# Reordering the opening phase (adaLN pieces, first norm, weight splits, first V/decay/K projections), with a later start for the side rides and a longer pause in the dt stage

A Trainium2 kernel in Tile, reviewed for correctness before it was run.

## The reference

~~~python
import jax
import jax.numpy as jnp
from jax import lax
import numpy as np
D_MODEL = 2048
BATCH = 1
SEQ = 256
DEPTH = 1
GRID_W = 64
CTX_LEN = 256
EPS = 1e-6
N_MOD = 6
GLA_HEADS = 4
GLA_DK = D_MODEL // 2
GLA_DV = D_MODEL
GLA_HK = GLA_DK // GLA_HEADS
GLA_HV = GLA_DV // GLA_HEADS
GLA_RANK = 16
GLA_NORMALIZER = 16.0
GLA_CHUNK = 64
SSD_DI = 2 * D_MODEL
SSD_HEADDIM = 64
SSD_HEADS = SSD_DI // SSD_HEADDIM
SSD_GROUPS = 8
SSD_HPG = SSD_HEADS // SSD_GROUPS
SSD_STATE = 128
SSD_CONV = 3
SSD_CHUNK = 128
SSD_CONV_CH = SSD_DI + 2 * SSD_GROUPS * SSD_STATE
PEER_HEADS = 8
PEER_NKEYS = 128
PEER_EXPERTS = PEER_NKEYS * PEER_NKEYS
PEER_DKEY = 256
PEER_TOPK = 16
PEER_BLOCK = 128
IN_SIZES = (GLA_DK, GLA_DK, GLA_DV, GLA_DV, GLA_RANK, GLA_RANK,
            SSD_DI, SSD_CONV_CH, SSD_HEADS, SSD_HEADS, 2 * D_MODEL)
IN_COLS = sum(IN_SIZES)
IN_SPLITS = [int(s) for s in np.cumsum(IN_SIZES)[:-1]]
kernel_name = 'hybrid_gla_ssd_peer_prefix_block'
def rmsnorm(x, w):
    xf = x.astype(jnp.float32)
    y = xf * lax.rsqrt(jnp.mean(xf * xf, axis=-1, keepdims=True) + EPS)
    return (y * w.astype(jnp.float32)).astype(x.dtype)
def modulate(h, shift, scale):
    return h * (1.0 + scale) + shift
def _chunks(t, size):
    b, l = t.shape[:2]
    return jnp.moveaxis(t.reshape(b, l // size, size, *t.shape[2:]), 1, 0)
def _unchunk(t):
    t = jnp.moveaxis(t, 0, 1)
    return t.reshape(t.shape[0], t.shape[1] * t.shape[2], *t.shape[3:])
def _flip(t):
    return jnp.flip(t, axis=1)
def gla_scan(q, k, v, g, s0):
    mask = jnp.tril(jnp.ones((GLA_CHUNK, GLA_CHUNK), dtype=bool))
    def step(s, inp):
        qc, kc, vc, gc = inp
        b = jnp.cumsum(gc, axis=1)
        b_last = b[:, -1]
        qd = qc * jnp.exp(b)
        kd = kc * jnp.exp(-b)
        a = jnp.where(mask, jnp.einsum('bihk,bjhk->bhij', qd, kd), 0.0)
        o = jnp.einsum('bhij,bjhv->bihv', a, vc) + jnp.einsum('bihk,bhkv->bihv', qd, s)
        kt = kc * jnp.exp(b_last[:, None] - b)
        s = s * jnp.exp(b_last)[..., None] + jnp.einsum('bjhk,bjhv->bhkv', kt, vc)
        return s, o
    s, o = lax.scan(step, s0, (_chunks(q, GLA_CHUNK), _chunks(k, GLA_CHUNK),
                               _chunks(v, GLA_CHUNK), _chunks(g, GLA_CHUNK)))
    return _unchunk(o), s
def ssd_scan(xs, dt, a, bm, cm, s0):
    mask = jnp.tril(jnp.ones((SSD_CHUNK, SSD_CHUNK), dtype=bool))
    def step(s, inp):
        xc, dtc, bc, cc = inp
        cum = jnp.cumsum(dtc * a, axis=1)
        cum_t = jnp.moveaxis(cum, 1, -1)
        seg = cum_t[..., :, None] - cum_t[..., None, :]
        decay = jnp.exp(jnp.where(mask, seg, -jnp.inf))
        cb = jnp.einsum('bign,bjgn->bgij', cc, bc)
        xdt = xc * dtc[..., None]
        y = jnp.einsum('bghij,bjghp->bighp', cb[:, :, None] * decay, xdt)
        y = y + jnp.einsum('bign,bghnp->bighp', cc, s) * jnp.exp(cum)[..., None]
        c_last = cum[:, -1]
        w = jnp.exp(c_last[:, None] - cum)[..., None] * xdt
        s = s * jnp.exp(c_last)[..., None, None] + jnp.einsum('bjgn,bjghp->bghnp', bc, w)
        return s, y
    s, y = lax.scan(step, s0, (_chunks(xs, SSD_CHUNK), _chunks(dt, SSD_CHUNK),
                               _chunks(bm, SSD_CHUNK), _chunks(cm, SSD_CHUNK)))
    return _unchunk(y), s
def dwconv2d(t, rows, w, b):
    bn, l, ch = t.shape
    img = t.reshape(bn, rows, l // rows, ch)
    y = lax.conv_general_dilated(
        img, w.reshape(SSD_CONV, SSD_CONV, 1, ch).astype(t.dtype), (1, 1), 'SAME',
        dimension_numbers=('NHWC', 'HWIO', 'NHWC'), feature_group_count=ch)
    return y.reshape(bn, l, ch) + b
def branch_core(h, rows, p, init):
    bn, l, _ = h.shape
    f32 = jnp.float32
    (q, k, v, r, lr_f, lr_b, z, xbc, dt_f, dt_b, gl) = jnp.split(h @ p['w_in'], IN_SPLITS, axis=-1)
    qh = q.reshape(bn, l, GLA_HEADS, GLA_HK).astype(f32) * GLA_HK ** -0.5
    kh = k.reshape(bn, l, GLA_HEADS, GLA_HK).astype(f32)
    vh = v.reshape(bn, l, GLA_HEADS, GLA_HV).astype(f32)
    def log_decay(lr, w2, b2):
        logit = (lr @ w2 + b2).astype(f32)
        return (jax.nn.log_sigmoid(logit) / GLA_NORMALIZER).reshape(bn, l, GLA_HEADS, GLA_HK)
    g_f = log_decay(lr_f, p['w_lr2_f'], p['b_lr_f'])
    g_b = log_decay(lr_b, p['w_lr2_b'], p['b_lr_b'])
    xbc = jax.nn.silu(dwconv2d(xbc, rows, p['conv_w'], p['conv_b']))
    xs, bm, cm = jnp.split(xbc, [SSD_DI, SSD_DI + SSD_GROUPS * SSD_STATE], axis=-1)
    xs = xs.reshape(bn, l, SSD_GROUPS, SSD_HPG, SSD_HEADDIM).astype(f32)
    bm = bm.reshape(bn, l, SSD_GROUPS, SSD_STATE).astype(f32)
    cm = cm.reshape(bn, l, SSD_GROUPS, SSD_STATE).astype(f32)
    def dt_act(dt, bias):
        return jax.nn.softplus((dt + bias).astype(f32)).reshape(bn, l, SSD_GROUPS, SSD_HPG)
    dtf = dt_act(dt_f, p['dt_bias_f'])
    dtb = dt_act(dt_b, p['dt_bias_b'])
    a_f = -jnp.exp(p['a_log_f'].astype(f32)).reshape(SSD_GROUPS, SSD_HPG)
    a_b = -jnp.exp(p['a_log_b'].astype(f32)).reshape(SSD_GROUPS, SSD_HPG)
    if init is None:
        zg = jnp.zeros((bn, GLA_HEADS, GLA_HK, GLA_HV), f32)
        zs = jnp.zeros((bn, SSD_GROUPS, SSD_HPG, SSD_STATE, SSD_HEADDIM), f32)
        init = (zg, zg, zs, zs)
    s_gf, s_gb, s_sf, s_sb = init
    o_f, s_gf = gla_scan(qh, kh, vh, g_f, s_gf)
    o_b, s_gb = gla_scan(_flip(qh), _flip(kh), _flip(vh), _flip(g_b), s_gb)
    o_gla = o_f + _flip(o_b)
    y_f, s_sf = ssd_scan(xs, dtf, a_f, bm, cm, s_sf)
    y_b, s_sb = ssd_scan(_flip(xs), _flip(dtb), a_b, _flip(bm), _flip(cm), s_sb)
    d = p['d_skip'].astype(f32).reshape(SSD_GROUPS, SSD_HPG)[..., None]
    y_ssd = y_f + _flip(y_b) + d * xs
    return (o_gla, r, y_ssd, z, gl), (s_gf, s_gb, s_sf, s_sb)
def branch_out(pieces, p):
    o_gla, r, y_ssd, z, gl = pieces
    bn, l = r.shape[:2]
    dtype = r.dtype
    f32 = jnp.float32
    o = o_gla * lax.rsqrt(jnp.mean(o_gla * o_gla, axis=-1, keepdims=True) + EPS)
    o = (o * p['gla_norm_w'].astype(f32)).reshape(bn, l, GLA_DV) * jax.nn.silu(r.astype(f32))
    y_a = o.astype(dtype) @ p['w_gla_out']
    y = y_ssd.reshape(bn, l, SSD_DI) * jax.nn.silu(z.astype(f32))
    y = y.reshape(bn, l, SSD_GROUPS, SSD_DI // SSD_GROUPS)
    y = y * lax.rsqrt(jnp.mean(y * y, axis=-1, keepdims=True) + EPS)
    y = y.reshape(bn, l, SSD_DI) * p['ssd_norm_w'].astype(f32)
    y_b = y.astype(dtype) @ p['w_ssd_out']
    ga, gb = jnp.split(jax.nn.sigmoid(gl + p['b_gate']), 2, axis=-1)
    return (ga * y_a + gb * y_b) @ p['w_o']
def peer(h, w_q, sub_keys, u, v):
    bn, l, d = h.shape
    t = h.reshape(-1, d)
    n_tok = t.shape[0]
    q = (t @ w_q).astype(jnp.float32).reshape(n_tok, PEER_HEADS, 2, PEER_DKEY // 2)
    s = jnp.einsum('thpd,hpkd->thpk', q, sub_keys.astype(jnp.float32))
    sv, si = lax.top_k(s, PEER_TOPK)
    cand = sv[:, :, 0, :, None] + sv[:, :, 1, None, :]
    cv, ci = lax.top_k(cand.reshape(n_tok, PEER_HEADS, PEER_TOPK * PEER_TOPK), PEER_TOPK)
    i1 = jnp.take_along_axis(si[:, :, 0], ci // PEER_TOPK, axis=-1)
    i2 = jnp.take_along_axis(si[:, :, 1], ci % PEER_TOPK, axis=-1)
    idx = i1 * PEER_NKEYS + i2
    gate = jax.nn.softmax(cv, axis=-1)
    nb = n_tok // PEER_BLOCK
    def block(args):
        tb, ib, gb = args
        ue = jnp.take(u, ib, axis=0)
        act = jax.nn.gelu(jnp.einsum('td,thkd->thk', tb, ue).astype(jnp.float32), approximate=False)
        ve = jnp.take(v, ib, axis=0)
        return jnp.einsum('thk,thkd->td', (act * gb).astype(tb.dtype), ve)
    y = lax.map(block, (t.reshape(nb, PEER_BLOCK, d),
                        idx.reshape(nb, PEER_BLOCK, PEER_HEADS, PEER_TOPK),
                        gate.reshape(nb, PEER_BLOCK, PEER_HEADS, PEER_TOPK)))
    return y.reshape(bn, l, d)
def setup_inputs(seed: int = 0) -> dict:
    key = jax.random.key(seed)
    ks = iter(jax.random.split(key, 40))
    f32 = jnp.float32
    def nrm(shape, scale):
        return jax.random.normal(next(ks), shape, f32) * scale
    def dt_bias(shape):
        dt = jnp.exp(jax.random.uniform(next(ks), shape, f32, float(np.log(1e-3)), float(np.log(1e-1))))
        return dt + jnp.log(-jnp.expm1(-dt))
    def a_log(shape):
        return jnp.log(jax.random.uniform(next(ks), shape, f32, 1.0, 16.0))
    D = D_MODEL
    return {
        'x': nrm((BATCH, SEQ, D), 1.0),
        'c': nrm((BATCH, D), 1.0),
        'ctx': nrm((BATCH, CTX_LEN, D), 1.0),
        'c_ctx': nrm((D,), 1.0),
        'w_ada': nrm((DEPTH, D, N_MOD * D), 0.5 * D ** -0.5),
        'b_ada': nrm((DEPTH, N_MOD * D), 0.01),
        'norm1_w': 1.0 + nrm((DEPTH, D), 0.01),
        'w_in': nrm((DEPTH, D, IN_COLS), D ** -0.5),
        'b_gate': nrm((DEPTH, 2 * D), 0.01),
        'w_lr2_f': nrm((DEPTH, GLA_RANK, GLA_DK), GLA_RANK ** -0.5),
        'b_lr_f': nrm((DEPTH, GLA_DK), 0.01),
        'w_lr2_b': nrm((DEPTH, GLA_RANK, GLA_DK), GLA_RANK ** -0.5),
        'b_lr_b': nrm((DEPTH, GLA_DK), 0.01),
        'gla_norm_w': 1.0 + nrm((DEPTH, GLA_HV), 0.01),
        'w_gla_out': nrm((DEPTH, GLA_DV, D), GLA_DV ** -0.5),
        'conv_w': nrm((DEPTH, SSD_CONV, SSD_CONV, SSD_CONV_CH), 1.0 / SSD_CONV),
        'conv_b': nrm((DEPTH, SSD_CONV_CH), 0.01),
        'a_log_f': a_log((DEPTH, SSD_HEADS)),
        'a_log_b': a_log((DEPTH, SSD_HEADS)),
        'dt_bias_f': dt_bias((DEPTH, SSD_HEADS)),
        'dt_bias_b': dt_bias((DEPTH, SSD_HEADS)),
        'd_skip': 1.0 + nrm((DEPTH, SSD_HEADS), 0.01),
        'ssd_norm_w': 1.0 + nrm((DEPTH, SSD_DI), 0.01),
        'w_ssd_out': nrm((DEPTH, SSD_DI, D), SSD_DI ** -0.5),
        'w_o': nrm((DEPTH, D, D), D ** -0.5),
        'norm2_w': 1.0 + nrm((DEPTH, D), 0.01),
        'peer_wq': nrm((DEPTH, D, PEER_HEADS * PEER_DKEY), D ** -0.5),
        'peer_keys': nrm((DEPTH, PEER_HEADS, 2, PEER_NKEYS, PEER_DKEY // 2), (PEER_DKEY // 2) ** -0.5),
        'peer_u': nrm((DEPTH, PEER_EXPERTS, D), D ** -0.5),
        'peer_v': nrm((DEPTH, PEER_EXPERTS, D), PEER_HEADS ** -0.5),
        'final_norm_w': 1.0 + nrm((D,), 0.01),
    }
def reference(x, c, ctx, c_ctx, w_ada, b_ada, norm1_w, w_in, b_gate, w_lr2_f, b_lr_f,
              w_lr2_b, b_lr_b, gla_norm_w, w_gla_out, conv_w, conv_b, a_log_f, a_log_b,
              dt_bias_f, dt_bias_b, d_skip, ssd_norm_w, w_ssd_out, w_o, norm2_w,
              peer_wq, peer_keys, peer_u, peer_v, final_norm_w):
    rows = x.shape[1] // GRID_W
    for layer in range(DEPTH):
        p = {
            'w_in': w_in[layer], 'b_gate': b_gate[layer],
            'w_lr2_f': w_lr2_f[layer], 'b_lr_f': b_lr_f[layer],
            'w_lr2_b': w_lr2_b[layer], 'b_lr_b': b_lr_b[layer],
            'gla_norm_w': gla_norm_w[layer], 'w_gla_out': w_gla_out[layer],
            'conv_w': conv_w[layer], 'conv_b': conv_b[layer],
            'a_log_f': a_log_f[layer], 'a_log_b': a_log_b[layer],
            'dt_bias_f': dt_bias_f[layer], 'dt_bias_b': dt_bias_b[layer],
            'd_skip': d_skip[layer], 'ssd_norm_w': ssd_norm_w[layer],
            'w_ssd_out': w_ssd_out[layer], 'w_o': w_o[layer],
        }
        mod_x = jnp.split((jax.nn.silu(c) @ w_ada[layer] + b_ada[layer])[:, None, :], N_MOD, axis=-1)
        mod_c = jnp.split((jax.nn.silu(c_ctx) @ w_ada[layer] + b_ada[layer])[None, None, :], N_MOD, axis=-1)
        hc = modulate(rmsnorm(ctx, norm1_w[layer]), mod_c[0], mod_c[1])
        hx = modulate(rmsnorm(x, norm1_w[layer]), mod_x[0], mod_x[1])
        core_c, ctx_states = branch_core(hc, 1, p, None)
        core_x, _ = branch_core(hx, rows, p, ctx_states)
        x = x + mod_x[2] * branch_out(core_x, p)
        hx2 = modulate(rmsnorm(x, norm2_w[layer]), mod_x[3], mod_x[4])
        x = x + mod_x[5] * peer(hx2, peer_wq[layer], peer_keys[layer], peer_u[layer], peer_v[layer])
        if layer < DEPTH - 1:
            ctx = ctx + mod_c[2] * branch_out(core_c, p)
            hc2 = modulate(rmsnorm(ctx, norm2_w[layer]), mod_c[3], mod_c[4])
            ctx = ctx + mod_c[5] * peer(hc2, peer_wq[layer], peer_keys[layer], peer_u[layer], peer_v[layer])
    return rmsnorm(x, final_norm_w)
_first_inputs = setup_inputs
def setup_inputs(seed=0):
    import zlib
    import numpy as np
    out = dict(_first_inputs(seed))
    spreads = {}
    factors = {}
    for name, (base, spread) in spreads.items():
        noise = np.random.default_rng([zlib.crc32(name.encode()), seed]).standard_normal(out[name].shape)
        drawn = base * np.exp(spread * noise) if base else spread * noise
        out[name] = jnp.asarray(drawn.astype(out[name].dtype))
    for name, factor in factors.items():
        out[name] = (out[name] * factor).astype(out[name].dtype)
    return out
_narrow_inputs = setup_inputs
def setup_inputs(seed=0):
    out = dict(_narrow_inputs(seed))
    wider = {'ctx': 3.24,
     'c_ctx': 4.79,
     'b_ada': 5.64,
     'norm1_w': 12.0,
     'b_gate': 12.0,
     'w_lr2_f': 4.46,
     'b_lr_f': 12.0,
     'w_lr2_b': 4.87,
     'b_lr_b': 12.0,
     'gla_norm_w': 12.0,
     'conv_b': 12.0,
     'd_skip': 12.0,
     'ssd_norm_w': 12.0,
     'norm2_w': 10.76,
     'final_norm_w': 6.22}
    for name, times in wider.items():
        mean = out[name].mean()
        out[name] = (mean + times * (out[name] - mean)).astype(out[name].dtype)
    return out
_drawn_inputs = setup_inputs
def setup_inputs(seed=0):
    import zlib
    import numpy as np
    out = dict(_drawn_inputs(seed))
    spreads = {}
    factors = {'b_gate': 5.229,
     'b_lr_f': 8.0,
     'b_lr_b': 8.0,
     'gla_norm_w': 3.7,
     'd_skip': 28.107,
     'a_log_f': 16.197,
     'a_log_b': 27.52,
     'dt_bias_f': 17.469,
     'dt_bias_b': 27.624,
     'ssd_norm_w': 2.772,
     'norm2_w': 2.858}
    for name, (base, spread) in spreads.items():
        noise = np.random.default_rng([zlib.crc32(name.encode()), seed]).standard_normal(out[name].shape)
        drawn = base * np.exp(spread * noise) if base else spread * noise
        out[name] = jnp.asarray(drawn.astype(out[name].dtype))
    for name, factor in factors.items():
        out[name] = (out[name] * factor).astype(out[name].dtype)
    return out
~~~

## The kernel before

This version passed the check below.

Parts that the change does not touch are left out, as marked.

~~~python
from collections import deque
from contextlib import ExitStack
import numpy as np
import concourse.bass as bass
import concourse.tile as tile
from concourse import mybir
from concourse._compat import with_exitstack
F32 = mybir.dt.float32
F32R = mybir.dt.float32r
U32 = mybir.dt.uint32
AF = mybir.ActivationFunctionType
OP = mybir.AluOpType
AX = mybir.AxisListType
PSUM = bass.MemoryType.PSUM
DRAM = bass.MemoryType.DRAM
P = 128
D = 2048
T = 256
KT = D // P
EPS = 1e-6
NLE = "natural_log_exp_and_others"
BACK = 14
class Stream:
    def __init__(self, nc, pool, loads, splits):
        self.nc, self.pool, self.loads, self.splits = nc, pool, loads, splits
        self.plan, self.raw, self.done = [], {}, {}
        self.cur = self.nd = self.ns = 0
        self.limit = self.side = None
        self.rides, self.aboard, self.nr = [], deque(), 0
    def _load(self, i):
        t = self.pool.tile([P, 1024], F32, name="raw", tag="raw", bufs=self.loads - self.splits)
        self.nc.sync.dma_start(t, self.plan[i])
        self.raw[i] = t
    def _split(self, i):
        t = self.raw.pop(i)
        hi = self.pool.tile([P, 1024], F32R, name="hi", tag="hi", bufs=self.splits + 1)
        lo = self.pool.tile([P, 1024], F32R, name="lo", tag="lo", bufs=self.splits + 1)
# ... lines 38 to 40 left out
    def board(self):
        n = 2 if self.side else 1
        while self.nr < len(self.rides) and len(self.aboard) + n <= (7 if self.side else 3):
            for _ in range(n):
                if not self.side:
                    t = self.pool.tile([P, 512], F32, name="ride", tag="ride", bufs=4)
                elif self.nr % 7 > 1:
                    t = self.side[0].tile([P, 1024], F32, name="raw0", tag="raw0", bufs=5)
                else:
                    t = self.side[1].tile([P, 1024], F32, name="s4", tag="s4", bufs=5)
                self.nc.sync.dma_start(t, self.rides[self.nr])
                self.aboard.append(t)
                self.nr += 1
    def alight(self):
        return [self.aboard.popleft() for _ in range(2)]
    def ahead(self):
        n = len(self.plan) if self.limit is None else self.limit
        while self.nd < min(n, self.cur + self.loads):
            self._load(self.nd)
            self.nd += 1
        while self.ns < min(n, self.cur + self.splits):
            self._split(self.ns)
            self.ns += 1
    def get(self):
        self.cur += 1
        self.ahead()
        return self.done.pop(self.cur - 1)
class Pairs(list):
    def __getitem__(self, at):
        p, k, tok = at
        return list.__getitem__(self, k // 2)[p, k % 2, tok]
@with_exitstack
def hybrid_block_kernel(ctx, tc, A, out):
# ... lines 74 to 76 left out
    consts = ctx.enter_context(tc.tile_pool(name="consts", bufs=1))
    streams = ctx.enter_context(tc.tile_pool(name="streams", bufs=1))
    dram = ctx.enter_context(tc.tile_pool(name="dram", bufs=1, space=DRAM))
    psum = ctx.enter_context(tc.tile_pool(name="psum", bufs=1, space=PSUM))
    st = Stream(nc, streams, 6, 3)
    def mmbank(shape=(P, 512)):
        return psum.tile(list(shape), F32, name="mm", tag="mm", bufs=4)
    def scbank(shape=(P, 512)):
        return psum.tile(list(shape), F32, name="sc", tag="sc", bufs=3)
    def cload(name, shape):
        t = consts.tile(list(shape), F32, name=name)
# ... lines 88 to 91 left out
    W = A["w_f"]
    Q0, K0, R0, Z0, X0, B0, C0, G0 = 0, 8, 16, 32, 64, 96, 104, 112
    FILL = 4
# ... lines 95 to 105 left out
    def unit_chunks(u):
        k, a, b = u
        first, n = {"k": (K0 + 2 * a + b, 1), "q": (Q0 + 2 * a, 2), "r": (R0 + 4 * a, 4), "xs": (X0 + 4 * a + b, 1),
                    "B": (B0 + a, 1), "C": (C0 + a, 1), "z": (Z0 + 4 * a + 2 * b, 2), "gl": (G0 + 2 * a, 2),
                    "v": (0, 0)}[k]
        if k == "v":
            return sum((v_chunks(a, q) for q in range(4)), [])
        if k == "k" and a < 2:
            return [W[first, 1]]
        return sum((f_chunks(W, first + i) for i in range(n)), [])
    START = []
    for c in range(10):
        todo = [("v", c - 2, 0), ("ld", c - 2, 0), ("v", c - 2, 1), ("ld", c - 2, 1)] if c > 1 else []
        if 4 < c < 9:
            todo.append(("k", c - 5, 0))
        for i in range(8):
            if c < 8 and i % 2:
                START.append(("ada", c, i // 2))
            if i == 3 and 0 < c < 9:
                START.append(("h", c - 1, 0))
            if todo:
                START.append(todo.pop(0))
    plan = []
    for k, a, b in START:
        if k == "ada":
            st.rides += [A["w_ada0"][a, 2 * b + i] for i in range(2)]
        elif k == "v" and b == 0:
            plan.append(A["w_v"][0, a])
        elif k == "ld" and b == 0 and a % 2 == 0:
            plan.append(A["w_ld"][a // 2])
        elif k == "k":
            plan.append(W[K0 + a, 0])
    st.limit = len(plan)
    ride = [A["w_ada1"][b, i] for b in range(15) for i in range(16)]
    start_rides = len(st.rides)
    st.rides += ride
    for u in units:
        plan += unit_chunks(u)
    assert len(plan) - st.limit >= len(ride)
    for f in range(16):
        plan += f_chunks(A["w_ga"], f)
# ... lines 147 to 151 left out
    QORD = [(j, e, h) for h in range(2) for j in range(2) for e in range(2)]
    QORD += [(j, e, h) for j in range(2, 8) for e in range(2) for h in range(2)]
    plan += [A["w_q"][2 * j + e, h] for j, e, h in QORD]
    NB = 32
    for b in range(NB + BACK):
        for i in range(4):
            if b < NB:
                plan += f_chunks(A["u"], 4 * b + i)
            if b >= BACK:
                plan += [A["v"][b - BACK, 2 * i + j] for j in range(2)]
    st.plan = plan
    es_h = ExitStack()
    hpool = es_h.enter_context(tc.tile_pool(name="hh", bufs=1))
    Hhi = hpool.tile([P, KT, 512], F32R, name="Hhi")
    Hlo = hpool.tile([P, KT, 512], F32R, name="Hlo")
    es_w = ExitStack()
    w4 = es_w.enter_context(tc.tile_pool(name="w4", bufs=1, reuse_waits="tile"))
    es_x = ExitStack()
    xp = es_x.enter_context(tc.tile_pool(name="xp", bufs=1))
    xc = xp.tile([P, KT, 512], F32, name="xc")
    cc = cload("cc", [P, KT, 2])
    for i in range(4):
        nc.sync.dma_start(xc[:, 4 * i:4 * i + 4], A["xc"][:, 4 * i:4 * i + 4])
    st.side = (xp, w4)
    st.board()
    st.ahead()
    jp = xp.tile([P, P], F32, name="jp")
    nc.gpsimd.iota(jp, pattern=[[1, P]], base=0, channel_multiplier=-1, allow_small_or_imprecise_dtypes=True)
    ident = consts.tile([P, P], F32, name="ident")
    nc.vector.tensor_scalar(ident, jp, 0.0, None, op0=OP.is_equal)
    sel2 = consts.tile([P, 2], F32, name="sel2")
    nc.vector.tensor_reduce(sel2, ident.rearrange("p (j m) -> p m j", m=32)[:, 0:2, :], axis=AX.X, op=OP.add)
    ones = consts.tile([P, P], F32, name="ones")
    nc.vector.memset(ones, 1.0)
    eps = consts.tile([P, 1], F32, name="eps")
    nc.vector.memset(eps, EPS)
    maskF = consts.tile([P, P], F32, name="maskF")
    nc.vector.tensor_scalar(maskF, jp, 0.0, None, op0=OP.is_ge)
    maskB = consts.tile([P, P], F32, name="maskB")
    nc.vector.tensor_scalar(maskB, jp, 0.0, None, op0=OP.is_le)
    selF, selB = (m.bitcast(U32)[:, None, :].to_broadcast([P, 2, P]) for m in (maskF, maskB))
    b_ada = cload("b_ada", [P, 96])
    nw1 = cload("nw1", [P, KT])
# ... lines 195 to 204 left out
    mods = consts.tile([P, 2, 96], F32, name="mods")
    cS = consts.tile([P, KT, 32], F32, name="cS")
# ... lines 207 to 209 left out
    adb = psum.tile([P, 512], F32, name="ad")
    def ada_piece(i, raws=None):
        raws = [r.rearrange("p (k n) -> p k n", k=2) for r in (raws or st.alight())]
        for g in range(4):
            mm_(adb[32 * g:32 * g + 32, :], cS[:, 4 * i + g, :], raws[g // 2][:, g % 2, :], start=i == 0, stop=i == 3,
                tile_position=(0, 32 * g), skip_group_check=True)
    def ada_out(b):
        sb = ada_sb()
# ... lines 218 to 221 left out
        for t in range(4):
            mm_(p2[:, t], sb[:, t * P:(t + 1) * P], sel2, start=True, stop=True)
        yield
        if b < 8:
            dst, bias = (v.rearrange("p m (s n) -> p s m n", s=2)[:, :, :, 2 * b:2 * b + 2]
                         for v in (mods[:, :, 0:32], b_ada[:, None, 0:32].to_broadcast([P, 2, 32])))
            nc.vector.tensor_add(dst, p2.rearrange("p (s n) m -> p s m n", s=2), bias)
        else:
            n = 4 * b
            nc.vector.tensor_add(mods[:, :, n:n + 4], p2.rearrange("p t m -> p m t"),
                                 b_ada[:, None, n:n + 4].to_broadcast([P, 2, 4]))
        ended.add(("ada", b))
        yield
    s1 = xp.tile([P, 2, KT], F32, name="s1")
    rs1 = xp.tile([P, 512], F32, name="rs1")
    def norm1():
        pst = scbank()
        for i in range(4):
            sq = [xp.tile([P, 512], F32, name="sq1", tag="sq1", bufs=3) for _ in range(2)]
            for j in range(4):
                nc.scalar.activation(sq[min(j, 1)], xc[:, 4 * i + j], AF.Square)
                if j:
                    nc.vector.tensor_add(sq[0], sq[0], sq[1])
            mm_(pst, ones, sq[0], start=i == 0, stop=i == 3)
            yield
        nc.scalar.activation(rs1, pst, AF.Ln, bias=eps, scale=1.0 / D)
        nc.scalar.activation(rs1, rs1, AF.Exp, scale=-0.5)
        for c in range(8):
            q = slice(2 * c, 2 * c + 2)
            nc.vector.tensor_mul(xc[:, q], xc[:, q], rs1[:, None, :].to_broadcast([P, 2, 512]))
            yield
    def h_pair(c):
        q = slice(2 * c, 2 * c + 2)
        nc.vector.scalar_tensor_tensor(s1[:, :, q], mods[:, :, 16 + 2 * c:18 + 2 * c], 1.0,
                                       nw1[:, None, q].to_broadcast([P, 2, 2]), op0=OP.add, op1=OP.mult)
        for k in (2 * c, 2 * c + 1):
            for m in range(2):
                s = slice(256 * m, 256 * m + 256)
                nc.vector.tensor_scalar(xc[:, k, s], xc[:, k, s], s1[:, m, k:k + 1], mods[:, m, k:k + 1],
                                        op0=OP.mult, op1=OP.add)
            nc.scalar.activation(Hhi[:, k], xc[:, k], AF.Copy)
        for k in (2 * c, 2 * c + 1):
            nc.vector.tensor_sub(Hlo[:, k], xc[:, k], Hhi[:, k].bitcast(F32))
    def mm3(ps, W2, h0, n, hi, lo, tok, start, stop):
        Whi, Wlo = (w.rearrange("p (k f) -> p k f", f=P) for w in W2)
        for j in range(n):
            k = h0 + j
            mm_(ps, Whi[:, j, :], hi[:, k, tok], start=start and j == 0, stop=False)
            mm_(ps, Whi[:, j, :], lo[:, k, tok], start=False, stop=False)
            mm_(ps, Wlo[:, j, :], hi[:, k, tok], start=False, stop=stop and j == n - 1)
    def v_part(pv, W2, k, j):
        Whi, Wlo = W2
        for tb in range(4):
            tok = slice(P * tb, P * tb + P)
            mm_(pv[tb], Hhi[:, k, tok], Whi[:, j, :], start=k == 0, stop=False)
            mm_(pv[tb], Hhi[:, k, tok], Wlo[:, j, :], start=False, stop=False)
            mm_(pv[tb], Hlo[:, k, tok], Whi[:, j, :], start=False, stop=k == KT - 1)
    def v_weights():
        return [w.rearrange("p (k f) -> p k f", k=2) for w in st.get()]
    bg, later, ended = [], [], set()
    ticks = 0
    ride_n, ride_sum = 0, None
    def step():
        todo = later[:]
        later.clear()
        for g in list(bg):
            if next(g, "end") == "end":
                bg.remove(g)
        for f in todo:
            f()
    def tick(riding=True):
        nonlocal ticks
        step()
        ticks += 1
        st.board()
        if riding and st.aboard and ride_n < 240:
            ride_piece()
    def ride_piece():
        nonlocal ride_n, ride_sum
        b, k = divmod(ride_n, KT)
        t = st.aboard.popleft()
        if k == 0:
            nc.vector.tensor_scalar(t, t, cS[:, k, 0:1], None, op0=OP.mult)
        else:
            nc.vector.scalar_tensor_tensor(t, t, cS[:, k, 0:1], ride_sum, op0=OP.mult, op1=OP.add)
        ride_sum = t
        ride_n += 1
        if k == KT - 1:
            bg.insert(0, ride_out(b, t))
    def ride_out(b, sums):
# ... lines 312 to 314 left out
        for j in range(t):
            mm_(p2[:, j:j + 1], sums[:, j * P:(j + 1) * P], ones[:, 0:1], start=True, stop=True)
        yield
        nc.vector.tensor_add(mods[:, 0, n:n + t], p2, b_ada[:, n:n + t])
        yield
    def drain():
        while bg or later:
            step()
    XT, CT = slice(0, 256), slice(0, 512)
    pv0 = [mmbank() for _ in range(4)]
    n1 = norm1()
    ada_sb = lambda: w4.tile([P, 512], F32, name="s4", tag="s4", bufs=5)
    plr = pdt = None
    Kt = {a: w4.tile([P, 2, 512], F32, name="s4", tag="s4", bufs=5) for a in range(2)}
    for k, a, b in START:
        if k == "ada":
            ada_piece(b)
            if st.nr < start_rides:
                st.board()
            if b == 3:
                bg.append(ada_out(a))
            next(n1, None)
            next(n1, None)
        elif k == "h":
            while ("ada", a) not in ended:
                step()
            h_pair(a)
        elif k == "v":
            if b == 0:
                wv = v_weights()
            v_part(pv0, wv, 2 * a + b, b)
        elif k == "ld":
            kt = 2 * a + b
            if kt == 0:
                plr, pdt = scbank(), scbank()
            if kt % 4 == 0:
                ld = [w.rearrange("p (w k f) -> p w k f", w=2, f=P) for w in st.get()]
            for w, pp in enumerate((plr, pdt)):
                Whi, Wlo = (t[:, w, kt % 4] for t in ld)
                mm_(pp, Whi, Hhi[:, kt, CT], start=kt == 0, stop=False)
                mm_(pp, Whi, Hlo[:, kt, CT], start=False, stop=False)
                mm_(pp, Wlo, Hhi[:, kt, CT], start=False, stop=kt == KT - 1)
        else:
            pk = scbank()
            mm3(pk, st.get(), 0, 8, Hhi, Hlo, CT, True, True)
            later.append(lambda a=a, pk=pk: nc.scalar.activation(Kt[a // 2][:, a % 2], pk, AF.Copy))
        step()
    es_x.close()
    wk = es_w.enter_context(tc.tile_pool(name="wk", bufs=1, reuse_waits="tile"))
    st.limit = st.side = None
    st.ahead()
    st.board()
    SZ = {"s1": 256, "s2": 512, "s4": 1024}
    NBUF = {"s1": 10, "s2": 22, "s4": 5}
    def wt(tag, shape, dtype=F32):
        assert int(np.prod(shape[1:])) <= SZ[tag]
        return (w4 if tag == "s4" else wk).tile(list(shape), dtype, name=tag, tag=tag, bufs=NBUF[tag])
    lrS = wk.tile([P, 512], F32R, name="lrS")
    nc.scalar.activation(lrS, plr, AF.Copy)
    nc.vector.tensor_sub(lrS[64:96], plr[64:96], lrS[64:96].bitcast(F32))
    o_d = dram.tile([P, KT, T], F32, name="o_d")
    y_d = dram.tile([P, 32, T], F32, name="y_d")
    g_d = dram.tile([P, 32, T], F32, name="g_d")
    cum_d = dram.tile([P, T], F32, name="cum_d")
    dec_d = dram.tile([P, 1], F32, name="dec_d")
    x1_d = dram.tile([P, KT, T], F32, name="x1_d")
    S = 1.0 / 16.0
    Df = wk.tile([P, 2, P], F32, name="Df")
    Db = wk.tile([P, 2, P], F32, name="Db")
# ... lines 384 to 395 left out
    def decay(hd):
# ... lines 397 to 404 left out
        def one(d, k):
            pl = scbank()
            mm_(pl, w2[:, d, k * P:(k + 1) * P], lrS, start=True, stop=True)
            bias = b_lr[:, d, 2 * hd + k:2 * hd + k + 1]
            B = Bt[hd][d]
            yield
            ab, mn = wt("s2", [P, 512]), wt("s2", [P, 512])
            nc.scalar.activation(ab, pl, AF.Abs, bias=bias)
            nc.vector.tensor_scalar(mn, pl, bias, 0.0, op0=OP.add, op1=OP.min)
            nc.scalar.activation(ab, ab, AF.Exp, scale=-1.0)
            nc.scalar.activation(ab, ab, AF.Ln, bias=1.0)
# ... lines 416 to 422 left out
            else:
                o, s, z = slice(257, 512), slice(256, 511), 256
            nc.vector.tensor_tensor_scan(B[:, k, o], ones[:, 0:1].to_broadcast([P, 255]), mn[:, s], 0.0, op0=OP.mult, op1=OP.add)
            nc.vector.memset(B[:, k, z:z + 1], 0.0)
            yield
        jobs = [one(d, k) for d in range(2) for k in range(2)]
        live = []
        while jobs or live:
            if jobs:
                live.append(jobs.pop(0))
            live = [j for j in live if next(j, "end") != "end"]
            yield
    def gla(hd):
        K, Q, V = Kt[hd], Qt[hd], Vt[hd]
        P1 = scbank((P, 4, P))
        E = []
        def exps(d):
            B = Bt[hd][d]
# ... lines 441 to 515 left out
        O = [wt("s2", [P, 2, 256]) for _ in range(2)]
# ... lines 517 to 533 left out
        for e in range(4):
            mm_(pm, ones, q2[e // 2][:, e % 2], start=e == 0, stop=e == 3)
        while hd not in Rt:
            yield
        yield
# ... lines 539 to 549 left out
    def gla_all():
        nxt = decay(0)
        for hd in range(4):
            yield from nxt
            while hd not in Vt or hd not in Qt:
                yield
            nxt = decay(hd + 1) if hd < 3 else iter(())
            for n, _ in enumerate(gla(hd)):
                if n >= 9:
                    next(nxt, None)
                yield
            ended.add(("gla", hd))
    tm = wk.tile([P, 8, P], F32, name="tm")
    decB = wk.tile([P, P], F32, name="decB")
    rows = (slice(0, 64), slice(64, 128))
    def dt_stage(pd):
        na = consts.tile([P, 1], F32, name="na")
# ... lines 567 to 604 left out
        s = slice(2 * P, 3 * P)
        nc.vector.tensor_scalar(w[rows[0], s], w[rows[0], s], cl[rows[0], 7:8], None, op0=OP.mult)
        s = slice(3 * P, 4 * P)
        nc.vector.tensor_scalar(w[rows[1], s], w[rows[1], s], cl[rows[1], 6:7], None, op0=OP.mult)
        nc.vector.tensor_mul(w, w, dt)
        nc.vector.tensor_copy(cl[rows[0], 8:9], cl[rows[0], 4:5])
        nc.vector.tensor_copy(cl[rows[1], 8:9], cl[rows[1], 5:6])
        nc.gpsimd.dma_start(dec_d, cl[:, 8:9])
        nc.gpsimd.dma_start(decB, dec_d.rearrange("r o -> o r").to_broadcast([P, P]))
        yield
        for half in range(2):
            pt = scbank((P, 4, P))
            for i in range(4):
                m = 4 * half + i
                src = dt[:, m * P:m * P + P] if m < 2 else w[:, (m - 2) * P:(m - 1) * P] if m < 6 else cum[:, (m - 6) * P:(m - 5) * P]
                nc.tensor.transpose(pt[:, i], src, ident)
            nc.scalar.activation(tm[:, 4 * half:4 * half + 4], pt, AF.Copy)
        yield
    def conv(ps, f, nx, o):
# ... lines 624 to 628 left out
        for t in (1, 3, 5, 7, 0, 2, 6, 8):
# ... lines 630 to 632 left out
            nc.vector.scalar_tensor_tensor(dst, xi[:, r0 + dr:r1 + dr, c0 + dc:c1 + dc], w[:, t:t + 1], dst,
                                           op0=OP.mult, op1=OP.add)
            if ctx_taps and t in (1, 5):
                u, d, r = ctx_taps.pop()
                nc.vector.scalar_tensor_tensor(o[:, d], ps[:, r], w[:, u:u + 1], o[:, d], op0=OP.mult, op1=OP.add)
            if t in (3, 7, 2):
                yield
    def hb(row):
        return row[:, :, None].to_broadcast([P, 8, 64])
    def ssd(g):
        X, Bf, C, Z = Xt[g], Bm[g], Ct[g], Zt[g]
        hs = [slice(64 * d + 8 * g, 64 * d + 8 * g + 8) for d in range(2)]
        v8 = lambda t: t.rearrange("p (h q) -> p h q", q=64)
        def load_cum(i):
# ... lines 647 to 649 left out
            for d in range(2):
                nc.gpsimd.dma_start(t[:, d], src[None, d].to_broadcast([P, 2, 256]))
            return t
        def turn(tb):
# ... lines 654 to 668 left out
        for n in range(2):
            s = slice(n * P, n * P + P)
            mm_(pC[:, n], Bf[:, s], C[:, s], start=True, stop=True)
        yield
        yield
# ... lines 674 to 676 left out
        for m in (maskF, maskB):
            t = wt("s1", [P, 2, P])
            nc.vector.tensor_mul(t, pC, m[:, None, :].to_broadcast([P, 2, P]))
            cbm.append(t)
        px = turn(2)
# ... lines 682 to 700 left out
        def seg(i):
            cu = cus[i]
            E = wt("s4", [P, 2, 2, 256])
# ... lines 704 to 729 left out
        for n in range(2):
            p = scbank()
            mm_(p, Bk[:, 2 + n], wx[n], start=True, stop=True)
            p1.append(p)
            S1[n] = wt("s2", [P, 512])
            nc.vector.tensor_mul(v8(S1[n]), v8(S0[n]), hb(decB[:, hs[n]]))
        yield
        Y = wt("s4", [P, 4, 256])
        def weigh_(i):
            cu, E = cus[i], Es[i]
            c4 = cu.rearrange("p d h t -> p (d h) t")
            nc.vector.tensor_mul(c4, c4, C[:, None, :].to_broadcast([P, 4, 256]))
            for d in range(2):
                nc.vector.tensor_mul(E[:, d], E[:, d],
                                     cbm[d].rearrange("p n i -> p (n i)")[:, None, :].to_broadcast([P, 2, 256]))
        def outs(i):
            cu, E = cus[i], Es[i]
            py = scbank((P, 256))
            for n in range(2):
                s = slice(n * P, n * P + P)
                for m in (2, 3, 0, 1):
                    for h in range(2):
# ... lines 752 to 757 left out
                        mm_(py[64 * h:64 * h + 64, s], lhsT, rhs, start=m == 2, stop=m == 1,
                            tile_position=(0, 64 * h), skip_group_check=True)
            ys.append(py)
        def evac(i):
# ... lines 762 to 770 left out
        for i in range(5):
# ... lines 772 to 781 left out
            if i < 4:
                yield
                if i < 3 or g < 7:
                    yield
        ended.add(("ssd", g))
# ... lines 787 to 794 left out
        pm = scbank((P, 256))
        mm_(pm, ones, q2[:, 0], start=True, stop=True)
        yield
        rs = wt("s1", [P, 256])
# ... lines 799 to 809 left out
    def ftile(ps, tok, first=0):
        for h in range(first, 2):
            mm3(ps, st.get(), 8 * h, 8, Hhi, Hlo, tok, h == first, h == 1)
            tick()
    def pair():
# ... lines 815 to 818 left out
    def wait(what):
        while what not in ended:
            step()
    def silu_group(g):
# ... lines 823 to 845 left out
    def gl_out(a, ps):
        t = op.tile([P, 2, 256], F32, name="mt", tag="mt", bufs=2) if op else wt("s2", [P, 2, 256])
# ... lines 848 to 853 left out
    def split_in(pool, src, n, hi, lo):
        for i in range(n // 4):
            t = op.tile([P, 4, T], F32, name="yr", tag="yr", bufs=2)
            nc.gpsimd.dma_start(t, src[:, 4 * i:4 * i + 4])
            if i % 2 == 0:
                hi.append(pool.tile([P, 8, T], F32R, name="yh", tag="yh", bufs=n // 8))
                lo.append(pool.tile([P, 8, T], F32R, name="yl", tag="yl", bufs=n // 8))
# ... lines 861 to 864 left out
    def open_out():
        nonlocal op
        es_w.close()
        op = es_o.enter_context(tc.tile_pool(name="op", bufs=1, side="right", reuse_waits="tile"))
        gate_load(0)
        gate_load(1)
    def gate_load(i):
        if i < 16:
            G.append(op.tile([P, 2, 256], F32, name="gt", tag="gt", bufs=3))
            nc.gpsimd.dma_start(G[-1], g_d[:, 2 * i:2 * i + 2])
    def to_out():
        while ("y", 7) not in ended:
            yield
        open_out()
        yield from split_in(op, o_d, 16, ohi, olo)
    for u in units:
        kind, a, b = u
        if kind == "k":
            if b == 0 and a > 1:
                Kt[a] = wt("s4", [P, 2, 512])
            ps = mmbank()
            ftile(ps, CT, int(a < 2))
            later.append(lambda a=a, b=b, ps=ps: k_out(a, b, ps))
        elif kind == "q":
            ps = pair()
            later.append(lambda a=a, ps=ps: q_out(a, ps))
        elif kind == "v":
            pv = [mmbank() for _ in range(4)]
            for i in range(8):
# ... lines 894 to 898 left out
            v_evac(a, pv)
        elif kind == "r":
            pr = [pair(), pair()]
            later.append(lambda a=a, pr=pr: r_out(a, pr))
        elif kind in ("xs", "B", "C"):
            nx = 1 if kind == "C" else 2
            ps = mmbank()
# ... lines 906 to 909 left out
            if kind == "xs":
                Xt.setdefault(a, []).append(o)
            elif kind == "B":
                Bm[a] = o
            else:
                Ct[a] = o
        elif kind == "z":
            Zt.setdefault(a, []).append(pair())
            if b == 1:
# ... lines 919 to 921 left out
                if a == 7:
                    bg.append(to_out())
        elif kind == "gl":
            ps = pair()
            later.append(lambda a=a, ps=ps: gl_out(a, ps))
# ... lines 927 to 929 left out
    mp = es_m.enter_context(tc.tile_pool(name="mp", bufs=1, reuse_waits="tile"))
    Ma, Mhi = [], Pairs()
    Mlo = mp.tile([P, KT, T], F32R, name="Mlo")
    es_y = ExitStack()
    yp = es_y.enter_context(tc.tile_pool(name="yp", bufs=1, reuse_waits="tile"))
    def gated(n, t, ps):
        gate_load(n + 2)
        if n < 15:
            nc.scalar.activation(G[1], G[1], AF.Sigmoid)
        nc.vector.tensor_mul(t, ps, G.pop(0))
    def oproj(ps, hi, lo):
        n = len(hi)
        for h in range(n):
            mm3(ps, st.get(), 0, 8, hi[h], lo[h], slice(0, 256), h == 0, h == n - 1)
    ysplit = split_in(yp, y_d, 32, yhi, ylo)
    nc.scalar.activation(G[0], G[0], AF.Sigmoid)
    for i in range(8):
        ps = mmbank((P, 2, 256))
        for e in range(2):
            oproj(ps[:, e], ohi, olo)
            next(ysplit, None)
        t = mp.tile([P, 2, T], F32, name="ma", tag="mx", bufs=8)
        gated(i, t, ps)
        Ma.append(t)
        step()
    for i in range(8):
# ... lines 956 to 958 left out
        t = op.tile([P, 2, 256], F32, name="mt", tag="mt", bufs=2)
        s = slice(2 * i, 2 * i + 2)
        gated(8 + i, t, ps)
        nc.vector.tensor_add(t, t, Ma.pop(0))
        h = mp.tile([P, 2, T], F32R, name="Mhi", tag="mx", bufs=8)
        nc.scalar.activation(h, t, AF.Copy)
# ... lines 965 to 968 left out
    x1p = es_o2.enter_context(tc.tile_pool(name="x1p", bufs=1, side="right", reuse_waits="tile"))
    x1 = x1p.tile([P, KT, T], F32, name="x1")
    fill = []
    def wo_load(i):
        if i < 8:
            nc.gpsimd.dma_start(x1[:, 2 * i:2 * i + 2], A["xc"][:, 2 * i:2 * i + 2, 0:256])
            if i < 2 * FILL:
                fill.append(x1p.tile([P, 1024], F32, name="fill", tag="fill", bufs=2 * FILL))
# ... lines 977 to 981 left out
    sc2 = x1p.tile([P, KT], F32, name="sc2")
    nc.vector.scalar_tensor_tensor(sc2, mods[:, 0, 64:80], 1.0, nw2, op0=OP.add, op1=OP.mult)
    def stats(s2, i):
        if i and i < 7:
            nc.gpsimd.tensor_tensor(acc, acc, s2, op=OP.add)
        if i >= 6:
            for e in range(2):
                mm_(pst, ones, (acc if i == 6 else s2)[:, e], start=i == 6 and e == 0, stop=i == 7 and e == 1)
    for i in range(8):
        ps = mmbank((P, 2, 256))
        for e in range(2):
            for h in range(2):
                mm3(ps[:, e], st.get(), 8 * h, 8, Mhi, Mlo, slice(0, 256), h == 0, h == 1)
        wo_load(i + 2)
        if prev:
# ... lines 997 to 1002 left out
        s2 = x1p.tile([P, 2, 256], F32, name="x1q", tag="x1q", bufs=3)
# ... lines 1004 to 1013 left out
    rs2 = x1p.tile([P, 256], F32, name="rs2")
# ... lines 1015 to 1017 left out
    h2p = ctx.enter_context(tc.tile_pool(name="h2p", bufs=1, side="left", reuse_waits="tile"))
    h2hi = h2p.tile([P, KT, T], F32R, name="h2hi")
    h2lo = h2p.tile([P, KT, T], F32R, name="h2lo")
# ... lines 1021 to 1031 left out
    r_d = dram.tile([KT, P], F32, name="r_d")
    def mod5_row():
        pr = scbank((KT, P))
        nc.tensor.transpose(pr, mods[:, 0, 80:96], ident)
        t = kp.tile([KT, P], F32, name="m5", tag="m5", bufs=1)
        nc.scalar.activation(t, pr, AF.Copy)
        nc.gpsimd.dma_start(r_d, t)
    ACT_ = {}
    ap_ = ctx.enter_context(tc.tile_pool(name="acts", bufs=1, reuse_waits="tile"))
    es_k = ExitStack()
    kp = es_k.enter_context(tc.tile_pool(name="kp", bufs=1, reuse_waits="tile"))
    keys = [kp.tile([P, 8, P], F32, name="keys", tag="cand", bufs=2) for _ in range(2)]
    for i in range(2):
        nc.gpsimd.dma_start(keys[i], A["keys"][:, 8 * i:8 * i + 8])
    iota = kp.tile([P, P], F32, name="iota")
    nc.gpsimd.iota(iota, pattern=[[1, P]], base=0, channel_multiplier=0, allow_small_or_imprecise_dtypes=True)
    sv = [kp.tile([P, 16, 16], F32, name=f"sv{t}") for t in range(2)]
    si = [kp.tile([P, 16, 16], F32, name=f"si{t}") for t in range(2)]
    pT = kp.tile([P, 3, 256], F32, name="pT")
    G_d = dram.tile([NB, P, 16, 4, 16], F32, name="G_d")
    TOP = bass.MemoryType
    def top16(rows):
        n = rows[0][2].shape[-1]
        s2 = [kp.tile([P, 256], F32, name="s2", tag="s2", bufs=2) for _ in rows]
# ... lines 1056 to 1065 left out
    def scores(i, ps):
        q = kp.tile([P, 2, 256], F32, name="qs", tag="o1", bufs=3)
# ... lines 1068 to 1071 left out
        for t in range(2):
            for e in range(2):
                mm_(pc[:, t, e], q[:, e, t * P:t * P + P], keys[i // 4][:, 2 * i % 8 + e], start=True, stop=True)
        sS = kp.tile([P, 2, 2, P], F32, name="sS", tag="o2", bufs=3)
        nc.scalar.activation(sS, pc, AF.Copy)
        yield
        for t in range(2):
            ix = kp.tile([P, 2, 16], U32, name="ix", tag="ix", bufs=2)
# ... lines 1080 to 1082 left out
    def pairs(t):
        v4 = sv[t].rearrange("p (h two) k -> p h two k", two=2)
        i4 = si[t].rearrange("p (h two) k -> p h two k", two=2)
        cv = kp.tile([P, 8, 16], F32, name="cv", tag="cv", bufs=1)
        ci = kp.tile([P, 8, 16], U32, name="ci", tag="ci", bufs=1)
        cands = []
        for h in range(0, 8, 4):
            cand = kp.tile([P, 4, 16, 16], F32, name="cand", tag="cand", bufs=2)
            nc.gpsimd.tensor_tensor(cand, v4[:, h:h + 4, 0, :, None].to_broadcast([P, 4, 16, 16]),
                                    v4[:, h:h + 4, 1, None, :].to_broadcast([P, 4, 16, 16]), op=OP.add)
            cands.append(cand)
        for _ in range(2):
# ... lines 1095 to 1099 left out
        tok = kp.tile([P, 3, 8, 16], F32, name="tok", tag="tok", bufs=1)
        eqs = []
        def total():
            eq, w, h = eqs.pop(0)
            nc.vector.tensor_reduce(tok[:, w, h:h + 4], eq, axis=AX.X, op=OP.add)
        for w in range(2):
            cu = kp.tile([P, 8, 16], U32, name="cu", tag="cu", bufs=2)
            cf = kp.tile([P, 8, 16], F32, name="cf", tag="cf", bufs=2)
# ... lines 1108 to 1112 left out
            for h in range(0, 8, 4):
                eq = kp.tile([P, 4, 16, 16], F32, name="eq", tag="cand", bufs=2)
                nc.vector.tensor_tensor(eq, cf[:, h:h + 4, :, None].to_broadcast([P, 4, 16, 16]),
                                        iota[:, None, None, 0:16].to_broadcast([P, 4, 16, 16]), op=OP.is_equal)
                nc.gpsimd.tensor_tensor(eq, eq, i4[:, h:h + 4, w, None, :].to_broadcast([P, 4, 16, 16]), op=OP.mult)
                yield
                if eqs:
# ... lines 1120 to 1123 left out
        gt = tok[:, 2]
        nc.vector.tensor_sub(gt, cv, cv[:, :, 0:1].to_broadcast([P, 8, 16]))
        nc.scalar.activation(gt, gt, AF.Exp)
        sm = kp.tile([P, 8], F32, name="sm", tag="sm", bufs=2)
        nc.vector.tensor_reduce(sm, gt, axis=AX.X, op=OP.add)
        nc.vector.reciprocal(sm, sm)
        nc.vector.tensor_mul(gt, gt, sm[:, :, None].to_broadcast([P, 8, 16]))
        yield
        pp = scbank((P, 3, P))
# ... lines 1133 to 1136 left out
    def gates(t):
        built, done = [], []
        def mul(q, o1, o2, Gs, c):
            pg = scbank((P, 4, P))
            for j in range(4):
                mm_(pg[:, j], o1[:, j], o2[:, j], start=True, stop=True)
            done.append((pg, q, Gs, c))
        def ev(pg, q, Gs, c):
# ... lines 1145 to 1148 left out
        for c in range(8 * t, 8 * t + 8):
            Gs = kp.tile([P, P, 16], F32, name="Gs", tag="Gs", bufs=2)
            for q in range(4):
                if (4 * c + q) % 4 != 3:
                    yield
                    while done:
                        ev(*done.pop(0))
                    while built:
                        mul(*built.pop(0))
                o1 = kp.tile([P, 4, P], F32, name="o1", tag="o1", bufs=3)
                o2 = kp.tile([P, 4, P], F32, name="o2", tag="o2", bufs=3)
# ... lines 1160 to 1164 left out
                n = 16 * c + 4 * q + 2
                nc.vector.tensor_tensor(o2[:, 2:4], iota[:, None, :].to_broadcast([P, 2, P]),
                                        pT[:, 1, n:n + 2, None].to_broadcast([P, 2, P]), op=OP.is_equal)
                built.append((q, o1, o2, Gs, c))
        while built or done:
            yield
            while done:
                ev(*done.pop(0))
            while built:
                mul(*built.pop(0))
# ... lines 1175 to 1178 left out
    ada_sb = lambda: kp.tile([P, 512], F32, name="o2", tag="o2", bufs=3)
# ... lines 1180 to 1192 left out
    def u_tile(b, i):
# ... lines 1194 to 1203 left out
        if i == 0:
            ACT_[b] = ap_.tile([P, 4, 256], F32, name="act", tag="act", bufs=BACK + 2)
# ... lines 1206 to 1213 left out
    vp = ctx.enter_context(tc.tile_pool(name="vp", bufs=1, reuse_waits="tile"))
    yacc = vp.tile([P, 2, D], F32, name="yacc")
    def gload(b):
        t = vp.tile([P, 16, 4, 16], F32, name="Gb", tag="Gb", bufs=2)
        nc.gpsimd.dma_start(t, G_d[b])
        return t
    def weigh(b, gb):
        a = ACT_.pop(b)
        hi = vp.tile([P, 4, 256], F32R, name="ph", tag="ph", bufs=2)
        lo = vp.tile([P, 4, 256], F32R, name="pl", tag="pl", bufs=2)
# ... lines 1224 to 1229 left out
    ssq = vp.tile([P, 2, 4], F32, name="ssq")
    def act_tile(shape):
        return ap_.tile(list(shape), F32, name="late", tag="act", bufs=BACK + 2)
# ... lines 1233 to 1255 left out
    def fin(t, i, y, ps):
        q = vp.tile([P, 512], F32, name="q3", tag="q3", bufs=3)
# ... lines 1258 to 1260 left out
    def square():
        for t, i, y in squares:
            q = vp.tile([P, 512], F32, name="q4", tag="q4", bufs=2)
# ... lines 1264 to 1267 left out
    def end(t):
        rs = vp.tile([P, 1], F32, name=f"rs{t}")
# ... lines 1270 to 1331 left out
def _layouts(I):
    f = lambda a: np.ascontiguousarray(a)
    L = {}
# ... lines 1335 to 1373 left out
def kernel(**inputs):
# ... lines 1375 to 1379 left out
    for k, a in lay.items():
        arrays[f"in_{k}_dram"] = a
        aps[k] = nc.dram_tensor(f"in_{k}_dram", a.shape, mybir.dt.from_np(a.dtype), kind="ExternalInput").ap()
    out = nc.dram_tensor("out_0_dram", (P, 2, D), F32, kind="ExternalOutput").ap()
# ... lines 1384 to 1389 left out
~~~

## The change

The opening phase is shortened by one round. Each pair of normalised input rows is projected in the same round that produces it, and the norm statistics are finished inside round 0 as explicit `norm` entries. The first weight loads are issued at once, but their hi/lo splits are held until the norm is done, so that Scalar and Vector reach the squares first. The per-pair multiply by `rs1` moves into `h_pair`, one pair ahead. The side rides wait for 16 ticks, and the dt stage leaves four steps for other work before its transposes.

~~~diff
--- before.py
+++ after.py
@@ -52,14 +52,14 @@
                 self.aboard.append(t)
                 self.nr += 1
     def alight(self):
         return [self.aboard.popleft() for _ in range(2)]
-    def ahead(self):
+    def ahead(self, splits=True):
         n = len(self.plan) if self.limit is None else self.limit
         while self.nd < min(n, self.cur + self.loads):
             self._load(self.nd)
             self.nd += 1
-        while self.ns < min(n, self.cur + self.splits):
+        while splits and self.ns < min(n, self.cur + self.splits):
             self._split(self.ns)
             self.ns += 1
     def get(self):
         self.cur += 1
@@ -113,19 +113,23 @@
         if k == "k" and a < 2:
             return [W[first, 1]]
         return sum((f_chunks(W, first + i) for i in range(n)), [])
     START = []
-    for c in range(10):
-        todo = [("v", c - 2, 0), ("ld", c - 2, 0), ("v", c - 2, 1), ("ld", c - 2, 1)] if c > 1 else []
-        if 4 < c < 9:
+    for c in range(9):
+        todo = [("v", c - 1, 0), ("ld", c - 1, 0), ("v", c - 1, 1), ("ld", c - 1, 1)] if c else []
+        if c > 4:
             todo.append(("k", c - 5, 0))
-        for i in range(8):
-            if c < 8 and i % 2:
-                START.append(("ada", c, i // 2))
-            if i == 3 and 0 < c < 9:
+        for i in range(4):
+            if c < 8:
+                START.append(("ada", c, i))
+            if c and i == 0:
                 START.append(("h", c - 1, 0))
-            if todo:
-                START.append(todo.pop(0))
+            if not c:
+                START.append(("norm", i, 0))
+            if c == 8 or i:
+                START += todo[:2 - (i > 1)]
+                del todo[:2 - (i > 1)]
+        START += todo
     plan = []
     for k, a, b in START:
         if k == "ada":
             st.rides += [A["w_ada0"][a, 2 * b + i] for i in range(2)]
@@ -173,9 +177,9 @@
     for i in range(4):
         nc.sync.dma_start(xc[:, 4 * i:4 * i + 4], A["xc"][:, 4 * i:4 * i + 4])
     st.side = (xp, w4)
     st.board()
-    st.ahead()
+    st.ahead(False)
     jp = xp.tile([P, P], F32, name="jp")
     nc.gpsimd.iota(jp, pattern=[[1, P]], base=0, channel_multiplier=-1, allow_small_or_imprecise_dtypes=True)
     ident = consts.tile([P, P], F32, name="ident")
     nc.vector.tensor_scalar(ident, jp, 0.0, None, op0=OP.is_equal)
@@ -242,15 +246,14 @@
                 nc.scalar.activation(sq[min(j, 1)], xc[:, 4 * i + j], AF.Square)
                 if j:
                     nc.vector.tensor_add(sq[0], sq[0], sq[1])
             mm_(pst, ones, sq[0], start=i == 0, stop=i == 3)
-            yield
+            if i != 1:
+                yield
         nc.scalar.activation(rs1, pst, AF.Ln, bias=eps, scale=1.0 / D)
         nc.scalar.activation(rs1, rs1, AF.Exp, scale=-0.5)
-        for c in range(8):
-            q = slice(2 * c, 2 * c + 2)
-            nc.vector.tensor_mul(xc[:, q], xc[:, q], rs1[:, None, :].to_broadcast([P, 2, 512]))
-            yield
+        nc.vector.tensor_mul(xc[:, 0:2], xc[:, 0:2], rs1[:, None, :].to_broadcast([P, 2, 512]))
+        yield
     def h_pair(c):
         q = slice(2 * c, 2 * c + 2)
         nc.vector.scalar_tensor_tensor(s1[:, :, q], mods[:, :, 16 + 2 * c:18 + 2 * c], 1.0,
                                        nw1[:, None, q].to_broadcast([P, 2, 2]), op0=OP.add, op1=OP.mult)
@@ -261,8 +264,11 @@
                                         op0=OP.mult, op1=OP.add)
             nc.scalar.activation(Hhi[:, k], xc[:, k], AF.Copy)
         for k in (2 * c, 2 * c + 1):
             nc.vector.tensor_sub(Hlo[:, k], xc[:, k], Hhi[:, k].bitcast(F32))
+        if c < 7:
+            q = slice(2 * c + 2, 2 * c + 4)
+            nc.vector.tensor_mul(xc[:, q], xc[:, q], rs1[:, None, :].to_broadcast([P, 2, 512]))
     def mm3(ps, W2, h0, n, hi, lo, tok, start, stop):
         Whi, Wlo = (w.rearrange("p (k f) -> p k f", f=P) for w in W2)
         for j in range(n):
             k = h0 + j
@@ -293,9 +299,9 @@
         nonlocal ticks
         step()
         ticks += 1
         st.board()
-        if riding and st.aboard and ride_n < 240:
+        if riding and st.aboard and ride_n < 240 and ticks > 16:
             ride_piece()
     def ride_piece():
         nonlocal ride_n, ride_sum
         b, k = divmod(ride_n, KT)
@@ -332,10 +338,12 @@
             if st.nr < start_rides:
                 st.board()
             if b == 3:
                 bg.append(ada_out(a))
-            next(n1, None)
-            next(n1, None)
+        elif k == "norm":
+            next(n1)
+            if a == 3:
+                st.ahead()
         elif k == "h":
             while ("ada", a) not in ended:
                 step()
             h_pair(a)
@@ -610,9 +618,10 @@
         nc.vector.tensor_copy(cl[rows[0], 8:9], cl[rows[0], 4:5])
         nc.vector.tensor_copy(cl[rows[1], 8:9], cl[rows[1], 5:6])
         nc.gpsimd.dma_start(dec_d, cl[:, 8:9])
         nc.gpsimd.dma_start(decB, dec_d.rearrange("r o -> o r").to_broadcast([P, P]))
-        yield
+        for _ in range(4):
+            yield
         for half in range(2):
             pt = scbank((P, 4, P))
             for i in range(4):
                 m = 4 * half + i
~~~

## The check

The check is the build for the chip, then a run in the instruction-level simulator with its race detector on. The run must end, and the outputs must be finite and agree with the reference within bounds. The ways it can end:

A. it passes
B. a data race: two accesses to the same memory (SBUF, PSUM or DRAM) that nothing orders, a PSUM bank conflict among them
C. a semaphore race: a wait that different increments can meet, or an increment or clear that is not ordered with a wait and can change what the wait sees
D. deadlock or hang: instructions wait on each other for ever, whether the build finds the cycle, the simulator stops, or the run times out
E. NaN or inf turns up in an output or on the way
F. wrong values: finite, but they differ from the reference by more than the check allows
G. a read of memory that was never written or still holds another tile's data, or an access out of bounds
H. the build refuses the kernel: no space, an operand or instruction that the hardware rules do not allow, or a check of the builder such as low-precision accumulation
I. the chip stops the program with an error

## The review, before the run

**START order.** Round 0 gives `ada(0,i), norm i` for i = 0..3. Rounds 1 to 7 give `ada(c,0), h(c-1), ada(c,1), v, ld, ada(c,2), v, ada(c,3), ld`, with `k(c-5)` appended from c = 5. Round 8 gives `h(7), v, ld, v, ld, k(3)`.
- `v_part` with k = 2(c-1) and 2(c-1)+1 follows `h_pair(c-1)`.
- `k(0)` needs rows 0..7, which are pairs 0..3; five pairs exist by then.
- The plan and the `st.get()` calls both walk START: 8 + 4 + 4 = 16 entries, equal to `st.limit`.

**norm1.** With `if i != 1: yield` there are yields after i = 0, 2 and 3, and one after the first multiply. That makes four, against four `next(n1)` calls, so no StopIteration. Pair 0 is scaled in `norm1`. `h_pair(c)` scales pair c+1 for c < 7, so pairs 1..7 are each scaled exactly once, before use. `rs1` and `xc` live in `xp`, which closes after `h(7)`.

**ada.** `ada_out(c)` is appended at `ada(c,3)` and the same iteration's `step()` starts it before `ada(c+1,0)` restarts `adb`. `h` loops on `("ada", a) not in ended`, so `mods` is written first. Rides are 64 for 32 `alight` calls, and `board` stops exactly at 64.

**Deferred splits.** `st.ahead(False)` emits loads 0..5 on three `raw` slots. Loads 3..5 wait for splits 0..2, which are emitted only after norm 3. In strict queue order, rides 6 and 7 would sit behind load 3, and the `adb` copy would sit ahead of the splits, closing a cycle. Apart from the dependencies it records and any order the kernel sets, Tile holds order only within a tag. Rides use `raw0`/`s4`, and splits need only raw 0..2 and free `hi`/`lo` slots, so both proceed. `done[0]` exists before the first `get`.

**hi/lo slots (4).** `get(m)` emits split m+3, which needs one of the four slots free, such as tile m-1's. The sequence is v0 0, ld0 1, v1 2, v2 3, ld1 4, v3 5, v4 6, ld2 7, k0 8, v5 9, k1 10, v6 11, ld3 12, k2 13, v7 14, k3 15. Split 11 is emitted at `k(0)`, while ld2, k0, v5 and k1 hold the four slots; ld2 is last used by `ld(5,1)`, which needs the later `h(5)`, but k0's own matmuls free a slot before that. `h(5)` takes no `hi` slot, and v5 was split at `get(5+1)`.

**s4 slots (5).** When `ada_out` writes its `sb`, at most two of six boarded rides are in `s4`. Adding two `Kt` and one `sb` makes five, which fits.

**PSUM.** 4 `mm` + 3 `sc` + 1 `ad` fill the eight banks. `pst` and the first `p2` come before `plr`/`pdt` in tag order; later `p2` and `pk` share the third `sc` slot, and each is freed by a copy or add that depends on nothing later. The PSUM page of the Trainium skill says a starting matmul clears the written bits of its bank over the quadrants it writes. `plr`, `pdt`, `pst` and the `pv0` tiles each own a bank, and the `adb` groups own separate quadrants, so the interleaving clears nobody's partial sum.

**Rides after START.** `ticks > 16` skips 16 ticks. Units outside V supply 284 chunk ticks (k 12, q 16, r 32, xs 64, B 16, C 16, z 64, gl 64). That leaves at least 268 for 240 rides. The `ride` tag holds three aboard plus the running sum in four slots. Those `mods` columns are read only after the units.

**dt_stage.** `tm` and `decB` are read by `ssd`. No visible `ended` entry gates this, so three extra steps matter only if `ssd(0)` starts early. It reads `Xt`, `Bm`, `Ct` and `Zt` of group 0, which cost 8 + 2 + 2 + 8 = 20 ticks, each with a `step()`. Holding its work tiles three steps longer costs slots only while few groups are live.

Numerics are the same operations on the same operands; shapes and pools are unchanged.

Least trust: slot order around the deferred splits, which relies on the scheduler passing blocked work; next the unseen start of `dt_stage`.

A 0.86, B 0.01, C 0.01, D 0.05, E 0.01, F 0.02, G 0.02, H 0.01, I 0.01

Forecast: A

## The result

The version deadlocked.

~~~text
DeadlockException: Deadlock detected!
Tile raw_104 (needed by I-105, InstDMACopy from kernel.py::32) is waiting for a slot of tag 'raw' (without tag= or offset=, a tile's tag is its name) of pool 'streams' (bufs=3); all of that tag's slots are held by raw_100, raw_102, raw_98.
If the tiles on a line above must be live at the same time, raise bufs= for their tag or give some of them another tag.
  line 1393, in kernel: with tile.TileContext(nc) as tc:
~~~

## The repair

A later version passed the same check. Against the failing version:

~~~diff
--- before.py
+++ after.py
@@ -49,19 +49,19 @@
                 else:
                     t = self.side[1].tile([P, 1024], F32, name="s4", tag="s4", bufs=5)
                 self.nc.sync.dma_start(t, self.rides[self.nr])
                 self.aboard.append(t)
                 self.nr += 1
     def alight(self):
         return [self.aboard.popleft() for _ in range(2)]
     def ahead(self, splits=True):
         n = len(self.plan) if self.limit is None else self.limit
-        while self.nd < min(n, self.cur + self.loads):
+        while self.nd < min(n, self.cur + self.loads if splits else self.loads - self.splits):
             self._load(self.nd)
             self.nd += 1
         while splits and self.ns < min(n, self.cur + self.splits):
             self._split(self.ns)
             self.ns += 1
     def get(self):
         self.cur += 1
         self.ahead()
         return self.done.pop(self.cur - 1)
~~~

## Why

**What the message pins.** Line 32 of the file is `nc.sync.dma_start(t, self.plan[i])` in `_load`. The tag `raw` has `bufs=self.loads - self.splits`, which is 6 - 3 = 3. The waiter is therefore a weight load, and the holders are three other weight loads.

The names rise by two (raw_98, raw_100, raw_102, raw_104), and I-105 directly follows raw_104. If tiles and instructions share one numbering, these are four `_load` calls with nothing between them. The `st.ahead()` after the `START` loop also issues loads in a row, but it follows the 64 opening rides, which would take 128 numbers by themselves, so numbers near 100 fit the first call, `st.ahead(False)`. The holders are then loads 0 to 2 and the waiter is load 3.

**Code order.** `st.ahead(False)` emits loads 0..5 in a row. Loads 0..2 take the three slots, and load 3 needs a slot that only a split can free. With `while splits and ...` the splits are not emitted there. They come from `st.ahead()` under `if a == 3:`, after `ada(0,0)` to `ada(0,3)` and the norm entries. Load 3 therefore waits for split 0, far later in the code, and each of splits 0..2 has one holder to release.

**How it can close.** Six rides are boarded before the loads. `ada(0,0)` to `ada(0,2)` use rides 0..5. Rides 6 and 7 are boarded after `ada(0,0)`, on the same `nc.sync` stream and behind load 3. `ada(0,3)` needs them.

The `step()` after `ada(0,3)` starts `ada_out(0)`, which takes `sb` and moves `adb` out of PSUM. That move appears to come before the splits in code order, on Scalar or Vector. If each stream keeps code order here:
- load 3 waits for split 0;
- split 0 is behind the `adb` move;
- the `adb` move waits for `ada(0,3)`;
- `ada(0,3)` waits for rides 6 and 7;
- rides 6 and 7 are behind load 3.

The version before also put load 3 ahead of split 0, but `ahead()` emitted the splits straight after the six loads. No ride was needed in between, and it passed.

**The repair.** The one changed line makes the bound `self.loads - self.splits` when `splits` is false. The early call then emits only loads 0..2, which fit the three slots, so no weight load on `nc.sync` waits for a slot while rides 6 to 13 are issued. Loads 3..5 are emitted in `st.ahead()` at the last norm entry, directly before splits 0..2, as in the version that passed.

This cures the ordering; it does not hide it from the checker. Little prefetch is lost, since loads 3..5 had no slot until the splits. The new `START` order, the moved multiply by `rs1`, `ticks > 16` and the four yields in `dt_stage` are unchanged in the passing version, so none of them needed repair. Raising the bufs of `raw`, as the message suggests, to 6 would also remove this wait, at 12 KiB more per partition if that space is free; not run.

**Not settled.** The message names one waiter and three holders, not the rest of the cycle. The bodies of `_split` and the move in `ada_out` are left out, so their engines are inferred. Data dependencies and tag order alone close no cycle in the printed code. The run shows that the builder did not reorder its way out, not which rule stopped it.

## On a chip

The build stops, so nothing reaches a chip. Were the streams emitted in the order inferred above, the engines would wait on each other for ever; the Trainium skill's page "Debugging Trainium Hangs" names an unsatisfiable set of semaphore waits as a cause of hangs. That rests on the code and that page; no chip run is shown.

## The review in hindsight

The review found the place and wrote out the likely cycle: "In strict queue order, rides 6 and 7 would sit behind load 3, and the `adb` copy would sit ahead of the splits, closing a cycle." It then dismissed it with "Tile holds order only within a tag" and "so both proceed", gave D 0.05 and forecast A.

The unchecked step was to take it that this work would be reordered, without checking for any order the kernel sets. No line of code closed the suspicion; only an assumption about the scheduler did. The review named "slot order around the deferred splits" as least trusted, yet its numbers did not follow.

Two facts in the code argued against it. `raw` has 3 slots and the early call emits 6 loads, so load 3 must block. In the version before, the splits that free those slots followed at once, whereas here rides that `ada(0,3)` needs are issued on the same `nc.sync` in between. That earlier version gave no evidence that the builder would get past that. The review's slot count for `s4` does not conflict with the message, which names only `raw` as waiting.

## What to carry to other kernels

When a change moves a tile's last reader later in the code, recount the slots at the old place: a first write beyond `bufs` may now have to wait for a moved reader to release a slot. Then list what is issued on the blocked stream between the two places, and ask whether the reader depends on any of it. If the argument for safety is that the scheduler will pass blocked work, keep deadlock as a serious forecast, and consider emitting no more loads ahead of that reader than there are slots.
